# A change to a kernel

A Trainium2 kernel in Tile. Each change is traced through the code before it is run; then its result is given, and at the end why.

## The inputs

From the reference program:

~~~python
D_MODEL = 1024
BATCH = 1
SEQ = 512
DEPTH = 2
CHUNK = 64
Q_BLOCK = 128
CONV_DIM = D_MODEL // 2
CONV_WIDTH = 3
HG_HEADS = 4
HG_DK = 128
HG_DV = (D_MODEL // 2) // HG_HEADS
HG_FDIM = HG_HEADS * HG_DK
HG_WIDTH = HG_HEADS * HG_DV
SB_HEADS = 16
SB_HEAD_DIM = D_MODEL // SB_HEADS
SB_WIDTH = SB_HEADS * SB_HEAD_DIM
D_FF = 4 * D_MODEL
N_EVEN = (DEPTH + 1) // 2
N_ODD = DEPTH // 2
AB_IN = 3 * CONV_DIM + 2 * HG_FDIM + 2 * HG_WIDTH
AB_MIX = CONV_DIM + HG_WIDTH
AB_SPLITS = [CONV_DIM, 2 * CONV_DIM, 3 * CONV_DIM,
             3 * CONV_DIM + HG_FDIM, 3 * CONV_DIM + 2 * HG_FDIM,
             3 * CONV_DIM + 2 * HG_FDIM + HG_WIDTH]
EPS = 1e-6
kernel_name = "hybrid_chunk_causal_conv_hgrn2_stickbreak"
_drawn_inputs = setup_inputs
def setup_inputs(seed: int = 0) -> dict:
    key = jax.random.key(seed)
    ks = jax.random.split(key, 20)
    nrm = lambda k, shape, s: jax.random.normal(k, shape, jnp.float32) * s
    gain = lambda k, shape: 1.0 + 0.02 * jax.random.normal(k, shape, jnp.float32)
    return {
        "x": nrm(ks[0], (BATCH, SEQ, D_MODEL), 1.0),
        "c": nrm(ks[1], (BATCH, D_MODEL), 1.0),
        "ada_w": nrm(ks[2], (DEPTH, D_MODEL, 6 * D_MODEL), 0.5 * D_MODEL ** -0.5),
        "ada_b": nrm(ks[3], (DEPTH, 6 * D_MODEL), 0.02),
        "norm_mix": gain(ks[4], (DEPTH, D_MODEL)),
        "norm_mlp": gain(ks[5], (DEPTH, D_MODEL)),
        "w_in_ab": nrm(ks[6], (N_EVEN, D_MODEL, AB_IN), D_MODEL ** -0.5),
        "conv_w": nrm(ks[7], (N_EVEN, CONV_WIDTH, CONV_DIM), CONV_WIDTH ** -0.5),
        "hg_norm": gain(ks[8], (N_EVEN, HG_WIDTH)),
        "lb_logits": nrm(ks[9], (DEPTH + 1, HG_FDIM), 0.1),
        "w_out_ab": nrm(ks[10], (N_EVEN, AB_MIX, D_MODEL), AB_MIX ** -0.5),
        "w_qkv": nrm(ks[11], (N_ODD, D_MODEL, 3 * SB_WIDTH), D_MODEL ** -0.5),
        "q_norm": gain(ks[12], (N_ODD, SB_HEAD_DIM)),
        "k_norm": gain(ks[13], (N_ODD, SB_HEAD_DIM)),
        "w_out_c": nrm(ks[14], (N_ODD, SB_WIDTH, D_MODEL), SB_WIDTH ** -0.5),
        "mlp_w1": nrm(ks[15], (DEPTH, D_MODEL, D_FF), D_MODEL ** -0.5),
        "mlp_w2": nrm(ks[16], (DEPTH, D_FF, D_MODEL), D_FF ** -0.5),
    }
def setup_inputs(seed=0):
    import zlib
    import numpy as np
    out = dict(_drawn_inputs(seed))
    spreads = {}
    factors = {'norm_mix': 4.766,
     'norm_mlp': 25.162,
     'hg_norm': 178.758,
     'lb_logits': 7.009,
     'q_norm': 200.0,
     'k_norm': 200.0,
     'w_qkv': 8.0,
     'w_out_c': 8.0}
    for name, (base, spread) in spreads.items():
        noise = np.random.default_rng([zlib.crc32(name.encode()), seed]).standard_normal(out[name].shape)
        drawn = base * np.exp(spread * noise) if base else spread * noise
        out[name] = __import__('jax').numpy.asarray(drawn.astype(out[name].dtype))
    for name, factor in factors.items():
        out[name] = (out[name] * factor).astype(out[name].dtype)
    return out
~~~

## The kernel

This version passes the check below. Parts that the changes do not touch are left out, as marked.

~~~python
import heapq
import math
import numpy as np
import concourse.bass as bass
from concourse import mybir
F32 = mybir.dt.float32
F32R = mybir.dt.float32r
PAT = mybir.dt.bfloat16
BF16 = mybir.dt.bfloat16
I32 = mybir.dt.int32
U8 = mybir.dt.uint8
AF = mybir.ActivationFunctionType
ALU = mybir.AluOpType
PSUM = bass.MemoryType.PSUM
P = 128
T = 512
NT = 8
EPS = 1e-6
RK = -1024.0 / 27.0
RN = -2.0
S_NMIX, S_NMLP, S_ADAB, S_CONV, S_HGN, S_LB, S_QN, S_KN, S_END = 0, 16, 32, 128, 140, 144, 156, 157, 158
C_ID, C_O32, C_HS, C_SEL4, C_KEEP = 0, 128, 160, 192, 320
C_SEL, C_LVL, C_NEG, C_END = 320, 832, 1280, 1408
ORDER0 = "x0 x1 x2 x3 x4 x5 x6 x7 a0 b0 w0 a1 b1 w1 a2 b2 w2 a3 b3 w3 a4 b4 w4 a5 b5 w5 a6 b6 w6 a7 b7 w7"
NSQ, NHALF = 5, 1
SHIFT1, SCALE1, GATE1, SHIFT2, SCALE2, GATE2 = range(6)
def constants():
    c = np.zeros((P, C_END), np.float32)
    c[:, C_ID:C_ID + P] = np.eye(P)
    c[:, C_O32:C_O32 + 32] = 1.0 / 128
    for j in range(2):
        c[64 * j:64 * j + 64, C_HS + 16 * j:C_HS + 16 * j + 16] = 1.0 / 64
        c[j:4:2, C_SEL4 + 64 * j:C_SEL4 + 64 * j + 64] = 1.0
    for g in range(4):
        c[32 * g, C_SEL + g * P:C_SEL + g * P + 64] = 1.0
        c[32 * g + 16, C_SEL + g * P + 64:C_SEL + (g + 1) * P] = 1.0
    s = np.arange(P)[:, None]
    t = np.arange(P)[None, :]
    for i in range(7):
        m = 1 << i
        full = (s // (2 * m) == t // (2 * m)) & (s % (2 * m) < m)
        c[:, C_LVL + 64 * i:C_LVL + 64 * (i + 1)] = full[:, np.arange(P) % (2 * m) >= m]
    c[:, C_NEG:C_NEG + P] = np.where(t >= s, 1e30, 0.0)
    return c
class Handle:
    def __init__(self, ring=None, t=None):
        self.ring, self.t, self.root, self.birth = ring, t, self, None
        self.writer, self.readers, self.users, self.end = None, [], 0, 0.0
    def parts(self, n=2):
        return [Part(self) for _ in range(n)]
class Part:
    def __init__(self, root):
        self.root, self.writer, self.readers = root, None, []
    @property
    def t(self):
        return self.root.t
class Ring:
    def __init__(self, make, n):
        self.make, self.slots, self.at, self.gate = make, [None] * n, 0, None
    def new(self):
        return Handle(self)
class Op:
    def __init__(self, eng, dur, fn, prio, at, lat):
        self.eng, self.dur, self.fn, self.prio, self.ready, self.lat = eng, dur, fn, prio, at, lat
        self.succ, self.pending, self.handles, self.births, self.placed = [], 0, [], [], False
class Graph:
    LAT, SELF = 0.3, 0.07
    def __init__(self, **free):
        self.ops, self.free = [], free
    def op(self, eng, dur, fn, r=(), w=(), prio=1, at=-9.0, lat=None, after=()):
        o = Op(eng, dur, fn, prio, at, self.LAT if lat is None else lat)
        deps = list(after)
        for h in r:
            if h.writer is not None:
                deps.append(h.writer)
        for h in w:
            deps += h.readers
            if h.writer is not None:
                deps.append(h.writer)
            elif h.root.birth is not None:
                deps.append(h.root.birth)
            elif h.root.ring is not None:
                o.births.append(h.root)
                h.root.birth = o
# ... lines 85 to 94 left out
    def wait(self, o, deps):
        for d in dict.fromkeys(deps):
            if d is not o:
                d.succ.append(o)
                o.pending += 1
    def chain(self, ops):
        for a, b in zip(ops, ops[1:]):
            self.wait(b, [a])
    def start_of(self, o, free):
        t, taken = max(free, o.ready), {}
        for h in o.births:
# ... lines 106 to 108 left out
            taken[h.ring] = k + 1
            old = h.ring.slots[(h.ring.at + k) % len(h.ring.slots)]
            if old is not None:
                if old.users:
# ... lines 113 to 115 left out
    def run(self):
        free, cands, left = self.free, {}, len(self.ops)
        for i, o in enumerate(self.ops):
            o.seq = i
            if not o.pending:
                cands.setdefault(o.eng, []).append(o)
        while left:
            best = None
            for eng, os in cands.items():
                at = [(t, o) for o in os for t in [self.start_of(o, free.get(eng, 0.0))] if t is not None]
                if at:
                    t0 = min(t for t, o in at)
                    t, o = min(((t, o) for t, o in at if t <= t0 + 1e-6), key=lambda c: (c[1].prio, c[1].seq))
                    if best is None or t < best[0]:
                        best = t, o
            if best is None:
                raise RuntimeError("no op can be placed")
            t, o = best
            cands[o.eng].remove(o)
            for h in o.births:
                r = h.ring
                r.slots[r.at] = h
                h.t = r.make(r.at)
                r.at = (r.at + 1) % len(r.slots)
            o.fn()
            o.placed = True
            free[o.eng] = end = t + o.dur
            for h in o.handles:
                h.users -= 1
                h.end = max(h.end, end)
            for d in o.succ:
                d.ready = max(d.ready, end + (o.lat if d.eng != o.eng else self.SELF if o.eng != "PE" else 0.0))
                d.pending -= 1
                if not d.pending:
                    cands.setdefault(d.eng, []).append(d)
            left -= 1
def act_us(n, psum=False, column=False):
    return 0.094 + n * 0.000833 - 0.042 * psum + 0.093 * column
def dve_us(n):
    return 0.068 + n * 0.00104
def trunk(tc, x_d, c_d, rep_d, small_d, const_d, ada_d, ws_d, win_d, wv_d, woab_d, w1_d, w2_d, wqk_d, wvc_d, woc_d, out_d):
# ... lines 157 to 160 left out
    def pool(name, space=None, stack=es):
        kw = {} if space is None else {"space": space}
        return stack.enter_context(tc.tile_pool(name=name, bufs=1, reuse_waits="tile", **kw))
    base = pool("base")
    wp = pool("wp")
    x = [base.tile([P, T], F32, name=f"x{i}", tag=f"x{i}") for i in range(NT)]
    small = base.tile([P, S_END], F32, name="small")
    cons = base.tile([P, C_KEEP], F32, name="cons")
    modr = base.tile([P, 96], F32, name="modr")
    modc = base.tile([P, 96], F32, name="modc")
    gsc = base.tile([P, 32], F32, name="gsc")
    lb = base.tile([P, 12], F32, name="lb")
    sel = base.tile([P, 512], F32R, name="sel")
    idb = base.tile([P, P], BF16, name="idb")
    negb = base.tile([P, P], BF16, name="negb")
    lvl = base.tile([P, 7 * 64], U8, name="lvl")
    ident = cons[:, C_ID:C_ID + P]
    ones = base.tile([P, P], F32, name="ones")
    o32 = cons[:, C_O32:C_O32 + 32]
    hs = cons[:, C_HS:C_HS + 32]
    sel4 = base.tile([4, P], F32R, name="sel4")
    def halves():
        return (slice(0, 256), slice(256, 512))
    H = halves()
    L0, L1, L2, TN = 8.0, 3.0, 2.5, 2.0
    FULL = slice(0, 512)
    def raw_w(src):
        raw = wp.tile([P, 1024], F32, name="wraw", tag="raw", bufs=3)
        sync.dma_start(raw, src)
        return raw
    def split_w(raw):
        hi = wp.tile([P, 1024], F32R, name="whi", tag="whi", bufs=4)
        act.copy(hi, raw)
        lo = wp.tile([P, 1024], F32R, name="wlo", tag="wlo", bufs=4)
        dve.tensor_tensor(lo, raw, hi.bitcast(F32), op=ALU.subtract)
        return hi, lo
    def load_w(src):
        return split_w(raw_w(src))
    def mm3(ps, w, wc, h, hs, start, stop):
        whi, wlo = w[0][:, wc], w[1][:, wc]
        pe.matmul(ps, whi, h[0][:, hs], start=start, stop=False)
        pe.matmul(ps, whi, h[1][:, hs], start=False, stop=False)
        pe.matmul(ps, wlo, h[0][:, hs], start=False, stop=stop)
    def ks(k):
        return slice(k * P, (k + 1) * P)
    def split(t_, hi, lo, sl=FULL):
        act.copy(hi[:, sl], t_[:, sl])
        dve.tensor_tensor(lo[:, sl], t_[:, sl], hi[:, sl].bitcast(F32), op=ALU.subtract)
    def rsqrt(ms, m, c, y):
        dve.tensor_scalar(m, ms, EPS, None, op0=ALU.add)
        rsqrt_of(m, c, y)
    def rsqrt_of(m, c, y):
        dve.tensor_scalar(y.bitcast(I32), m.bitcast(I32), -0.5, 1597463007.0, op0=ALU.mult, op1=ALU.add)
        dve.tensor_tensor(c, y, y, op=ALU.mult)
        dve.tensor_tensor(c, c, m, op=ALU.mult)
        dve.scalar_tensor_tensor(c, c, -10.0 / 3, c, op0=ALU.add, op1=ALU.mult)
        dve.scalar_tensor_tensor(y, c, 5.0, y, op0=ALU.add, op1=ALU.mult)
        dve.tensor_tensor(c, y, y, op=ALU.mult)
        dve.tensor_tensor(c, c, m, op=ALU.mult)
        dve.scalar_tensor_tensor(y, c, -64.0 / 3, y, op0=ALU.add, op1=ALU.mult)
        return y
    LS = 2.0 ** -44
    eps_b = base.tile([P, 1], F32, name="eps_b")
    ls_b = base.tile([P, 1], F32, name="ls_b")
    def rsqrt_act(ms, a, y):
        act.activation(a, ms, AF.Ln, scale=LS, bias=eps_b)
        act.activation(y, a, AF.Exp, scale=-0.5, bias=ls_b)
        rsqrt_step(ms, a, y)
    def rsqrt_step(ms, a, y):
        dve.scalar_tensor_tensor(a, ms, EPS, y, op0=ALU.add, op1=ALU.mult)
        dve.tensor_tensor(a, a, y, op=ALU.mult)
        dve.scalar_tensor_tensor(y, a, -3.0, y, op0=ALU.add, op1=ALU.mult)
    def log_exp_tables():
        tc.keep_in_program_order(act.preload_act_table_set("natural_log_exp_and_others"))
    adap_s = ExitStack()
    adap = pool("adap", stack=adap_s)
    mx_s = ExitStack()
    mp = pool("mix", stack=mx_s)
    mps_s = ExitStack()
    mps = pool("mps", PSUM, mps_s)
    def acc():
        return mps.tile([P, T], F32, name="acc", tag="acc", bufs=4)
    def lv():
        return mps.tile([P, T], F32, name="lv", tag="lv", bufs=2)
    def misc():
        return mps.tile([P, T], F32, name="misc", tag="misc", bufs=2)
    sacc = [acc() for _ in range(4)] + [lv() for _ in range(2)]
    msp = [misc()[:, :256] for _ in range(2)]
    sacc += [misc() for _ in range(2)]
    cb = adap.tile([P, 1024], F32, name="cb")
    start_s = ExitStack()
    start_s.enter_context(tc.manual_schedule(engines={mybir.EngineType.PE, mybir.EngineType.DVE, mybir.EngineType.Activation,
                                                      mybir.EngineType.SP}))
    dve.memset(eps_b, LS * EPS)
    dve.memset(ls_b, 0.5 * math.log(LS))
    dve.memset(ones, 1.0 / 1024)
    log_exp_tables()
    c8 = mp.tile([8, P], F32, name="c8")
    s8 = mp.tile([8, P], F32, name="s8")
    rep8 = mp.tile([8, 1024], F32, name="rep8", tag="Ft")
    lg = [small[:, S_LB + 4 * r:S_LB + 4 * r + 4] for r in range(3)]
    mx, ex, rs = lb[:, 8:12], base.tile([P, 12], F32, name="lbe"), lb[:, 4:8]
    gain = adap.tile([P, 32], F32, name="gain")
    adb = adap.tile([P, 96], F32, name="adb")
    def prepare_columns():
        dve.tensor_scalar(gain, small[:, S_NMIX:S_NMIX + 32], 1.0 / RN, None, op0=ALU.mult)
        dve.tensor_copy(adb, small[:, S_ADAB:S_ADAB + 96])
        for l in range(2):
            for v in (SCALE1, SCALE2):
                c = adb[:, l * 48 + v * 8:l * 48 + v * 8 + 8]
                dve.tensor_scalar(c, c, 1.0, None, op0=ALU.add)
    def lower_bound():
        dve.tensor_tensor(mx, lg[0], lg[1], op=ALU.max)
        dve.tensor_tensor(mx, mx, lg[2], op=ALU.max)
        for r in range(3):
            dve.tensor_tensor(ex[:, 4 * r:4 * r + 4], lg[r], mx, op=ALU.subtract)
        act.activation(ex, ex, AF.Exp)
        dve.tensor_tensor(rs, ex[:, 0:4], ex[:, 4:8], op=ALU.add)
        dve.tensor_tensor(rs, rs, ex[:, 8:12], op=ALU.add)
        dve.reciprocal(rs, rs)
        dve.tensor_tensor(lb[:, 0:4], ex[:, 0:4], rs, op=ALU.mult)
        dve.tensor_scalar(lb[:, 4:8], lb[:, 0:4], -1.0, 1.0, op0=ALU.mult, op1=ALU.add)
    def late_constants():
        act.dma_start(cons, const_d[:, :C_KEEP])
        ctmp = [wp.tile([P, 1024], F32, name="ctmp", tag="raw", bufs=3) for _ in range(2)]
        act.dma_start(ctmp[0][:, :640], const_d[:, C_SEL:C_SEL + 640])
        act.dma_start(ctmp[1][:, :448], const_d[:, C_SEL + 640:C_END])
        act.copy(sel, ctmp[0][:, 0:512])
        act.copy(sel4, cons[0:4, C_SEL4:C_SEL4 + P])
        act.copy(lvl[:, 0:P], ctmp[0][:, 512:640])
        act.copy(lvl[:, P:7 * 64], ctmp[1][:, 0:320])
        act.copy(negb, ctmp[1][:, 320:448])
        act.copy(idb, ident)
    def ada_dot(l, v, f, raw):
        scr = adap.tile([P, 1024], BF16, name="ascr", tag="ascr", bufs=1)
        col = l * 48 + v * 8 + f
        dve.tensor_tensor_reduce(out=scr, in0=raw, in1=cb, scale=1.0, scalar=0.0, op0=ALU.mult, op1=ALU.add,
                                 accum_out=modr[:, col:col + 1])
    def ada_piece(l, v, f):
        ada_dot(l, v, f, raw_w(ada_d[l, v, f]))
    def ada_done(l, v, f0, f1):
        c0, c1 = l * 48 + v * 8 + f0, l * 48 + v * 8 + f1
        if v in (SCALE1, SCALE2):
            o = l * 16 + (0 if v == SCALE1 else 8)
            g = (8 if v == SCALE2 else 0) * 2 + l * 8
            o0, o1 = o + f0, o + f1
            dve.tensor_tensor(gsc[:, o0:o1], modr[:, c0:c1], adb[:, c0:c1], op=ALU.add)
            dve.tensor_tensor(gsc[:, o0:o1], gsc[:, o0:o1], gain[:, g + f0:g + f1], op=ALU.mult)
        else:
            dve.tensor_tensor(modc[:, c0:c1], modr[:, c0:c1], adb[:, c0:c1], op=ALU.add)
    def mcol(l, v, f):
        c = l * 48 + v * 8 + f
        return modc[:, c:c + 1]
# ... lines 314 to 318 left out
    def background(n):
        for _ in range(min(n, len(todo))):
            l, v, f = todo.pop(0)
            ada_piece(l, v, f)
            if f == 7:
                ada_done(l, v, 0, 8)
    hT = [None] * NT
    def new_h():
        for i in range(NT):
            hT[i] = (base.tile([P, T], F32R, name=f"hh{i}", tag=f"hh{i}"), base.tile([P, T], F32R, name=f"hl{i}", tag=f"hl{i}"))
    def h_tile(i, y, sl, l, which, ysl):
        t_ = base.tile([P, T], F32, name="nt", tag="nt", bufs=2)
        g = l * 16 + which * 8 + i
        sh = mcol(l, SHIFT1 if which == 0 else SHIFT2, i)
        dve.scalar_tensor_tensor(t_[:, sl], x[i][:, sl], gsc[:, g:g + 1], y[:, ysl], op0=ALU.mult, op1=ALU.mult)
        act.activation(hT[i][0][:, sl], t_[:, sl], AF.Identity, bias=sh)
        dve.scalar_tensor_tensor(hT[i][1][:, sl], t_[:, sl], sh, hT[i][0][:, sl].bitcast(F32), op0=ALU.add, op1=ALU.subtract)
    class Norm:
        def __init__(self, l, which, direct):
            self.l, self.which, self.direct = l, which, direct
            self.acc, self.begun, self.sq = None, set(), {}
        def add(self, o, sl):
            hs = [h for h in H if sl.start <= h.start < sl.stop]
            if o not in self.direct and not self.begun.intersection(h.start for h in hs):
                if self.acc is None:
                    self.acc = base.tile([P, T], F32, name="nss", tag="nss")
                self.begun.update(h.start for h in hs)
                act.activation(self.acc[:, sl], x[o][:, sl], AF.Square)
                return
            q = base.tile([P, T], F32, name="nsq", tag="nsq", bufs=2)
            act.activation(q[:, sl], x[o][:, sl], AF.Square)
            if o in self.direct:
                for h in hs:
# ... lines 352 to 354 left out
        def finish(self, ps, hf):
            sl = H[hf]
            parts = [self.acc] + [self.sq[o, sl.start] for o in self.direct]
            for i, q in enumerate(parts):
                pe.matmul(ps, ones, q[:, sl], start=(i == 0), stop=(i == len(parts) - 1))
            a = base.tile([P, 256], F32, name="na", tag="na")
            y = base.tile([P, 256], F32, name="ny", tag="ny", bufs=2)
            rsqrt_act(ps, a, y)
            for i in range(NT):
                h_tile(i, y, sl, self.l, self.which, slice(0, 256))
    def x_add(o, ps, sl, l, v):
        dve.scalar_tensor_tensor(x[o][:, sl], ps, mcol(l, v, o), x[o][:, sl], op0=ALU.mult, op1=ALU.add)
    new_h()
    def start():
        S = Graph(SP=1.65, ACT=1.9, DVE=0.95)
        H_ = Handle
        def on(eng, us, fn, r=(), w=(), prio=0, **kw):
            return S.op(eng, us, fn, r, w, prio, **kw)
        def on_dve(n, *a, **kw):
            return on("DVE", dve_us(n), *a, **kw)
        def on_act(n, *a, psum=False, column=False, **kw):
            return on("ACT", act_us(n, psum, column), *a, **kw)
        def load(us, tile_, src, h, eng=sync, **kw):
            return on("SP", us, lambda: eng.dma_start(tile_() if callable(tile_) else tile_, src), (), (h,), lat=0.95, **kw)
        hx, hc, hs8, hrep, hsm = [H_() for _ in range(NT)], H_(), H_(), H_(), H_()
        loads = []
        def load_x(i):
            loads.append(load(0.73, x[i], x_d[i], hx[i]))
        raws, whis, wlos = [Ring(lambda k, n=n, dt=dt, b=b: wp.tile([P, 1024], dt, name=n, tag=n, bufs=b), b)
                            for n, dt, b in (("raw", F32, 3), ("whi", F32R, 4), ("wlo", F32R, 4))]
        er = {v: Ring(lambda k, v=v: mp.tile([P, 1024], F32, name="eraw", tag=f"y{2 * k + (v == SHIFT1)}"), 2) for v in (SCALE1, SHIFT1)}
        nts = Ring(lambda k: base.tile([P, T], F32, name="nt", tag="nt", bufs=2), 2)
        ews, ws = {}, {}
        def load_e(v, f):
            h = ews[v, f] = er[v].new()
            loads.append(load(1.46, lambda: h.t, ada_d[0, v, f], h))
        def load_s(f, src=None):
            h = ws[f] = raws.new()
            loads.append(load(1.46, lambda: h.t, ws_d[f] if src is None else src, h))
        loads.append(load(0.5, c8, c_d, hc))
        loads.append(load(0.5, rep8, rep_d, hrep))
        loads.append(load(0.3, small, small_d, hsm, eng=act))
        for what in ORDER0.split():
            if what[0] == "x":
                load_x(int(what[1]))
            elif what[0] == "w":
                load_s(int(what[1]))
            else:
                load_e(SCALE1 if what[0] == "a" else SHIFT1, int(what[1]))
        load_s(8, wv_d[0])
        on_act(128, lambda: act.activation(s8, c8, AF.Exp, scale=-1.0), (hc,), (hs8,))
        on("DVE", 1.3, lambda: (dve.tensor_scalar(s8, s8, 1.0, None, op0=ALU.add), dve.reciprocal(s8, s8),
                                dve.tensor_tensor(s8, s8, c8, op=ALU.mult)), (hc,), (hs8,))
        hcb, hps = H_().parts(), [H_() for _ in range(8)]
        for j in range(2):
            on("PE", 1.72, lambda j=j: [pe.matmul(sacc[j][:, ks(k)], rep8[:, ks(4 * j + k)], s8, start=(k == 0), stop=(k == 3),
                                                  skip_group_check=True) for k in range(4)], (hs8, hrep), (hps[j],))
            on_dve(T, lambda j=j: dve.tensor_copy(cb[:, j * T:j * T + T], sacc[j]), (hps[j],), (hcb[j],))
        hcol = H_()
        on_dve(300, prepare_columns, (hsm,), (hcol,), 3)
        sqa, hsq = base.tile([P, T], F32, name="nss", tag="nss"), H_()
        sqs = Ring(lambda k: base.tile([P, T], F32, name="nsq", tag="nsq", bufs=2), 2)
        parts = [(sqa, hsq)]
        for i in range(NT):
            if i == 0:
                on_act(T, lambda: act.activation(sqa, x[0], AF.Square), (hx[0],), (hsq,))
            elif i < NSQ:
                q = sqs.new()
                on_act(T, lambda i=i, q=q: act.activation(q.t, x[i], AF.Square), (hx[i],), (q,))
                on_dve(T, lambda q=q: dve.tensor_tensor(sqa, sqa, q.t, op=ALU.add), (q, hsq), (hsq,))
            else:
                t_, q = mp.tile([P, 2, T], F32, name="sqt", tag=("F2", "Q2", "A", "Kt")[i - NSQ])[:, 0], H_()
                on_act(T, lambda i=i, t_=t_: act.activation(t_, x[i], AF.Square), (hx[i],), (q,))
                parts.append((t_, q))
        hm = [H_() for _ in range(2)]
        for n, (t_, q) in enumerate(parts):
            for hf, sl in enumerate(H):
                on("PE", 0.43, lambda n=n, t_=t_, hf=hf, sl=sl: pe.matmul(msp[hf], ones, t_[:, sl], start=(n == 0),
                                                                          stop=(n == len(parts) - 1)), (q,), (hm[hf],))
        a0 = mp.tile([P, T], F32, name="a0", tag="u0")
        y0 = mp.tile([P, 2, T], F32, name="y0", tag="Qt")[:, 0]
        ha, hy = [H_() for _ in range(2)], [H_() for _ in range(2)]
        for hf, sl in enumerate(H):
            on_act(256, lambda hf=hf, sl=sl: act.activation(a0[:, sl], msp[hf], AF.Ln, scale=LS, bias=eps_b), (hm[hf],), (ha[hf],),
                   psum=True, column=True)
            on_act(256, lambda sl=sl: act.activation(y0[:, sl], a0[:, sl], AF.Exp, scale=-0.5, bias=ls_b), (ha[hf],), (hy[hf],),
                   column=True)
            on_dve(1140, lambda hf=hf, sl=sl: rsqrt_step(msp[hf], a0[:, sl], y0[:, sl]), (hm[hf],), (ha[hf], hy[hf]))
        order = []
        for k in range(NT):
            hsc, hsh = H_(), H_()
            for v, h in ((SCALE1, hsc), (SHIFT1, hsh)):
                e = ews[v, k]
                on_dve(1024, lambda v=v, e=e, k=k: ada_dot(0, v, k, e.t), (e, *hcb), (h,), 1)
            on_dve(8, lambda k=k: dve.scalar_tensor_tensor(gsc[:, k:k + 1], modr[:, 8 + k:9 + k], adb[:, 8 + k:9 + k], gain[:, k:k + 1],
                                                           op0=ALU.add, op1=ALU.mult), (hcol,), (hsc,), 1)
            on_dve(8, lambda k=k: dve.tensor_tensor(modc[:, k:k + 1], modr[:, k:k + 1], adb[:, k:k + 1], op=ALU.add), (hcol,), (hsh,), 1)
            t_, hh_, hl_ = nts.new(), [H_() for _ in range(2)], [H_() for _ in range(2)]
            tp_ = t_.parts()
            cuts = [(hf, sl, (hf,)) for hf, sl in enumerate(H)] if k < NHALF else [(0, FULL, (0, 1))]
            for hf, sl, fs in cuts:
                n = sl.stop - sl.start
                on_dve(n + 54, lambda k=k, t_=t_, sl=sl: dve.scalar_tensor_tensor(
                    t_.t[:, sl], x[k][:, sl], gsc[:, k:k + 1], y0[:, sl], op0=ALU.mult, op1=ALU.mult),
                    (hx[k], hsc, *[hy[f] for f in fs]), [tp_[f] for f in fs], 0)
                on_act(n, lambda k=k, t_=t_, sl=sl: act.activation(hT[k][0][:, sl], t_.t[:, sl], AF.Identity, bias=modc[:, k:k + 1]),
                       (hsh, *[tp_[f] for f in fs]), [hh_[f] for f in fs], 0, column=True)
# ... lines 462 to 464 left out
            w = weights_of(S, on_act, on_dve, ws[k], whis.new(), wlos.new())
            for n, (wi, hi_) in enumerate(((0, 0), (1, 0), (0, 1))):
                h = hl_ if hi_ else hh_
                if k == NT - 1:
                    break
                for hf, sl, fs in cuts if not hi_ else [(0, FULL, (0, 1))]:
                    order.append(on("PE", 8 * 0.000417 * (sl.stop - sl.start), lambda k=k, wi=wi, hi_=hi_, sl=sl, w=w: [pe.matmul(
                        sacc[j][:, sl], w[wi].t[:, ks(j)], hT[k][hi_][:, sl], start=(k == 0 and wi == 0 and hi_ == 0 and sl.start == 0),
                        stop=False, skip_group_check=True) for j in range(8)], (w[wi], *[h[f] for f in fs]), hps, 1))
            else:
                continue
            for j in range(8):
                order.append(on("PE", 0.64, lambda k=k, j=j, w=w: [pe.matmul(
                    sacc[j], w[wi].t[:, ks(j)], hT[k][hi_], start=False, stop=(hi_ == 1), skip_group_check=True)
                    for wi, hi_ in ((0, 0), (1, 0), (0, 1))], (*w, *hh_, *hl_), (hps[j],), 1))
        wv0 = weights_of(S, on_act, on_dve, ws[8], whis.new(), wlos.new())
        S.chain(order)
        S.chain(loads)
        S.run()
        return wv0[0].t, wv0[1].t
    def weights_of(S, on_act, on_dve, raw, hi, lo):
        on_act(1024, lambda: act.copy(hi.t, raw.t), (raw,), (hi,), 1)
        on_dve(1024, lambda: dve.tensor_tensor(lo.t, raw.t, hi.t.bitcast(F32), op=ALU.subtract), (raw, hi), (lo,), 1)
        return hi, lo
# ... lines 489 to 492 left out
    order_s = ExitStack()
    order_s.enter_context(tc.manual_schedule(engines={mybir.EngineType.PE}))
    clk, heap, count = [0.0], [], [0]
    def later(delay, fn):
        count[0] += 1
        heapq.heappush(heap, (clk[0] + delay, count[0], fn))
    def run_due(t):
        clk[0] = max(clk[0], t)
        heapq.heappop(heap)[2]()
    def run(gen):
        for dt in gen:
            clk[0] += dt
            while heap and heap[0][0] <= clk[0]:
                run_due(0.0)
    def flush():
        while heap:
            run_due(heap[0][0])
    def steps(gen):
        def go():
            for d in gen:
                later(d, go)
                return
        go()
    Ft = mp.tile([P, 2, T], F32, name="Ft", tag="Ft")
    Qt = mp.tile([P, 2, T], F32, name="Qt", tag="Qt")
    silu = [None] * 4
    def do_hf(ps, F_, j, h):
        act.activation(F_[:, j], ps, AF.Sigmoid)
        dve.tensor_scalar(F_[:, j], F_[:, j], lb[:, 4 + h:5 + h], lb[:, h:h + 1], op0=ALU.mult, op1=ALU.add)
    def do_hg(ps, h):
        silu[h] = mp.tile([P, T], F32, name=f"silu{h}", tag=f"silu{h}")
        act.activation(silu[h], ps, AF.Sigmoid)
        dve.tensor_tensor(silu[h], ps, silu[h], op=ALU.mult)
    act.copy(Qt[:, 0], sacc[0])
    dve.tensor_copy(Qt[:, 1], sacc[1])
    for j in range(2):
        do_hf(sacc[2 + j], Ft, j, j)
    F2 = mp.tile([P, 2, T], F32, name="F2", tag="F2")
    Q2 = mp.tile([P, 2, T], F32, name="Q2", tag="Q2")
    for j in range(2):
        do_hf(sacc[4 + j], F2, j, 2 + j)
    for j in range(2):
        act.copy(Q2[:, j], sacc[6 + j])
    vt = [mp.tile([P, T], F32, name=f"vt{t}", tag=f"vt{t}") for t in range(4)]
    def v_g():
# ... lines 538 to 554 left out
    def lin(i, use, *args):
        ps = acc()
        w = load_w(win_d[i])
        for k in range(NT):
            mm3(ps, w, ks(k), hT[k], FULL, k == 0, k == NT - 1)
            yield 0.64
        use(ps, *args)
    osb = [None] * 4
    def hgrn_pair(hp, F_, Q_):
        K_ = mp.tile([P, 2, T], F32, name="Kt", tag="Kt")
# ... lines 565 to 568 left out
        A = mp.tile([P, 2, T], F32, name="A", tag="A")
        A2 = [mp.tile([P, 768], F32, name=f"A2{j}", tag=f"A2{j}") for j in range(2)]
# ... lines 571 to 578 left out
        def level(i, m):
            ps = lv()
            for j in range(2):
                for c in range(4):
                    qs = Q_[:, j, ks(c)].rearrange("p (n two m) -> p n two m", two=2, m=m)[:, :, 1, :]
                    o_ = ps[:, (4 * j + c) * 64:(4 * j + c + 1) * 64].rearrange("p (n m) -> p n m", m=m)
                    pe.matmul(o_, K_[:, j, ks(c)], qs, start=True, stop=True)
            mask = lvl[:, 64 * i:64 * (i + 1)].rearrange("p (n m) -> p n m", m=m)
            av = A.rearrange("p a (c n two m) -> p (a c) n two m", c=4, two=2, m=m)[:, :, :, 1, :]
            pv = ps.rearrange("p (a n m) -> p a n m", a=8, m=m)
            dve.copy_predicated(av, mask.unsqueeze(1).broadcast_to([P, 8, 64 // m, m]), pv)
            clk[0] += 1.7
# ... lines 591 to 595 left out
        for i in range(1, 9):
# ... lines 597 to 603 left out
            if i < 8:
                nt = mp.tile([P, n], F32, name=f"T{n}", tag=f"T{n}")
# ... lines 606 to 624 left out
        for j in range(2):
# ... lines 626 to 633 left out
            for c in range(2):
                seq.append((po[:, 256:512], vh[c], A2[j][:, 256 + c * 256:512 + c * 256]))
            for n_, (o_, l_, r_) in enumerate(seq):
                pe.matmul(o_, l_, r_, start=(n_ == 0), stop=(n_ == len(seq) - 1), skip_group_check=True)
            osb[h] = mp.tile([P, T], F32, name=f"osb{h}", tag=f"osb{h}")
            act.copy(osb[h], po)
            clk[0] += 2.1
        steps(o_norm() if hp else hgrn_pair(1, F2, Q2))
    y = [None] * NT
    def o_norm():
        yield 2.0
        rows = misc()
        for h in range(4):
            q = base.tile([P, T], F32, name="nsq", tag="nsq", bufs=2)
            act.activation(q, osb[h], AF.Square)
            pe.matmul(rows[32 * h:32 * h + 32], o32, q, start=True, stop=True)
            clk[0] += 0.2
            yield 0.8
        mc = mp.tile([P, 2, T], F32, name="mc", tag="Kt")
        e = mp.tile([P, 2, T], F32, name="e", tag="Ft")[:, 0]
        rsqrt(rows, mc[:, 0], mc[:, 1], e)
        ehl = mp.tile([P, 2, T], F32R, name="ehl", tag="Qt")
        split(e, ehl[:, 0], ehl[:, 1])
        yield 12.0
        for h in range(4):
# ... lines 659 to 662 left out
            hgn = base.tile([P, 1], F32, name=f"hgn{h}")
            dve.tensor_scalar(hgn, small[:, S_HGN + h:S_HGN + h + 1], 1.0 / RK, None, op0=ALU.mult)
            dve.scalar_tensor_tensor(osb[h], osb[h], hgn, bc, op0=ALU.mult, op1=ALU.mult)
            dve.tensor_tensor(osb[h], osb[h], silu[h], op=ALU.mult)
            yh = mp.tile([P, T], F32R, name="ybh", tag=f"vt{h}")
            if h == 0:
                yl01 = mp.tile([P, 2, T], F32R, name="ybl", tag="A")
            yl = yl01[:, h] if h < 2 else mp.tile([P, T], F32R, name="ybl", tag=f"A2{h - 2}")
# ... lines 671 to 679 left out
    def conv(i):
        p3 = []
        for r in range(3):
            yield from lin(4 + 3 * i + r, p3.append)
            background(1)
            if r == 0:
                cv = mp.tile([P, T], F32, name="cv", tag="cv", bufs=2)
                act.copy(cv, p3[0])
            elif r == 1:
                u = mp.tile([P, T + 2], F32, name="u", tag="u")
                pool_e.memset(u[:, 0:2], 0.0)
                dve.tensor_tensor(u[:, 2:T + 2], p3[1], cv, op=ALU.mult)
                cw = [small[:, S_CONV + 4 * r + i:S_CONV + 4 * r + i + 1] for r in range(3)]
                dve.tensor_scalar(cv, u[:, 2:T + 2], cw[2], None, op0=ALU.mult)
                dve.scalar_tensor_tensor(cv, u[:, 1:T + 1], cw[1], cv, op0=ALU.mult, op1=ALU.add)
                dve.scalar_tensor_tensor(cv, u[:, 0:T], cw[0], cv, op0=ALU.mult, op1=ALU.add)
        dve.tensor_tensor(cv, p3[2], cv, op=ALU.mult)
        yy = mp.tile([P, 2, T], F32R, name="yy", tag=f"y{i}")
# ... lines 698 to 705 left out
    nrm = Norm(0, 1, (5, 6, 7))
    order = (4, 5, 6, 7, 0, 1, 2, 3)
    def proj(os, w, sl):
        ps = [acc()[:, :sl.stop - sl.start] for _ in os]
        for part in (order[:4], order[4:]):
            for i, o in enumerate(os):
                for k in part:
                    mm3(ps[i], w[i], ks(k), y[k], sl, k == order[0], k == order[-1])
                    yield 0.00125 * (sl.stop - sl.start)
        for i, o in enumerate(os):
            x_add(o, ps[i], sl, 0, GATE1)
            nrm.add(o, sl)
# ... lines 718 to 720 left out
    for hf in range(2):
# ... lines 722 to 731 left out
    def acc(n=T):
        bank[0] += 1
        b = (bank[0] - 1) % 8
        return pp.tile([P, T], F32, name=f"b{b}", tag=f"b{b}")[:, :n]
    def mlp(l, last, hp, head):
        hid = [None] * 16
        def relu2(j, ps):
            hid[j] = (hp.tile([P, T], F32R, name="hidh", tag=f"hidh{j}"), hp.tile([P, T], F32R, name="hidl", tag=f"hidl{j}"))
            r = hp.tile([P, T], F32, name="relu", tag="relu", bufs=2)
            act.activation(r, ps, AF.Relu)
            s_ = hp.tile([P, T], F32, name="relu2", tag="relu2", bufs=2)
            act.activation(s_, r, AF.Square)
            split(s_, *hid[j])
        nrm = Norm(1, 0, (5, 6, 7)) if not last else None
# ... lines 746 to 783 left out
    def mlp_head(l, nin, hp):
        w = [load_w(w1_d[l, j]) for j in range(3)]
        later(TN, lambda: nin.finish(acc(256), 1))
        hid = [(hp.tile([P, T], F32R, name="hidh", tag=f"hidh{j}"), hp.tile([P, T], F32R, name="hidl", tag=f"hidl{j}"))
               for j in range(3)]
        def head(hf):
            ps = [acc(256) for _ in range(3)]
            for k in range(NT):
                for j in range(3):
                    mm3(ps[j], w[j], ks(k), hT[k], H[hf], k == 0, k == NT - 1)
                yield 0.96
            for j in range(3):
                r = hp.tile([P, T], F32, name="relu", tag="relu", bufs=2)
                act.activation(r[:, :256], ps[j], AF.Relu)
                s_ = hp.tile([P, T], F32, name="relu2", tag="relu2", bufs=2)
                act.activation(s_[:, H[hf]], r[:, :256], AF.Square)
                split(s_, *hid[j], H[hf])
        run(head(0))
# ... lines 802 to 809 left out
    order_s.close()
    order_s.enter_context(tc.manual_schedule(engines={mybir.EngineType.PE, mybir.EngineType.DVE, mybir.EngineType.Activation,
                                                      mybir.EngineType.SP}))
    at_s, ap = ExitStack(), None
    G = Graph(SP=-9.0)
    def ring(where, shape, dt, name, n=1):
        return Ring(lambda k: (where() if callable(where) else where).tile(shape, dt, name=name, tag=name, bufs=n), n)
    def bank_ring(bs):
        r = Ring(lambda k: pp.tile([P, T], F32, name=f"b{bs[k]}", tag=f"b{bs[k]}"), len(bs))
        for k, b in enumerate(bs):
            if b in banks:
                r.slots[k] = tail[banks[b]]
        return r
# ... lines 823 to 830 left out
    def in_ap(shape, dt, name, n=1):
        r = ring(lambda: ap, shape, dt, name, n)
        ap_rings.append(r)
        return r
# ... lines 835 to 843 left out
    def h_parts(tiles):
        ps = [(hi.parts(), lo.parts()) for hi, lo in tiles]
        return [[(hi[hf], lo[hf]) for hi, lo in ps] for hf in range(2)]
    hh = h_parts([[Handle(t=t_) for t_ in hl] for hl in hT])
    def on_act(n, fn, r, w, prio=1, psum=False, column=False, **kw):
        return G.op("ACT", act_us(n, psum, column), fn, r, w, prio, **kw)
    def on_dve(n, fn, r, w, prio=1, **kw):
        return G.op("DVE", dve_us(n), fn, r, w, prio, **kw)
    def on_pe(dur, fn, r, w, prio=0, **kw):
        return G.op("PE", dur, fn, r, w, prio, **kw)
    kg = base.tile([P, 1], F32, name="kg")
    dve.tensor_scalar(kg, small[:, S_QN:S_QN + 1], 0.125 / (RK * RK), None, op0=ALU.mult)
    dve.tensor_tensor(kg, kg, small[:, S_KN:S_KN + 1], op=ALU.mult)
    UNITS = ((1, 0), (2,), (3,))
    def spans_of(i):
        spans, off = [], 0
        for b in UNITS[i]:
            spans.append((b, off, P * (b + 1)))
            off += P * (b + 1)
        return spans, off
    pats = []
    def open_attention():
# ... lines 866 to 869 left out
        pat, at = ap.tile([P, 2560], PAT, name="pat"), 0
# ... lines 871 to 879 left out
    loads = []
    def weights(src):
        raw, hi, lo = raws.new(), whis.new(), wlos.new()
        loads.append(G.op("SP", 1.5, lambda: sync.dma_start(raw.t, src), (), (raw,), 1, lat=2.1))
        on_act(1024, lambda: act.copy(hi.t, raw.t), (raw,), (hi,), 1)
        on_dve(1024, lambda: dve.tensor_tensor(lo.t, raw.t, hi.t.bitcast(F32), op=ALU.subtract), (raw, hi), (lo,), 1)
        return hi, lo
    def mm3h(ps, cut, w, wc, hs_, hs, start, stop, n, **kw):
        h = hs_[0]
        def fn():
            mm3(cut(ps.t), (w[0].t, w[1].t), wc, (h[0].t, h[1].t), hs, start, stop)
        return on_pe(3 * (n * 0.000417 + 0.002), fn, w + tuple(a for h_ in hs_ for a in h_), (ps,), 1, **kw)
    class NormTasks:
        def __init__(self, direct, acc=None, begun=()):
            self.direct, self.acc, self.sq, self.begun = direct, (acc or ring(base, [P, T], F32, "nss").new()).parts(), {}, set(begun)
        def add(self, o, hf):
            sl, acc = H[hf], self.acc[hf]
            if o in self.direct or hf in self.begun:
                q = nsqs.new()
                on_act(256, lambda: act.activation(q.t[:, sl], x[o][:, sl], AF.Square), (xh[o, hf],), (q,), 0)
                if o in self.direct:
                    self.sq[o, hf] = q
                else:
                    on_dve(256, lambda: dve.tensor_tensor(acc.t[:, sl], acc.t[:, sl], q.t[:, sl], op=ALU.add), (q, acc), (acc,), 0)
                return
            self.begun.add(hf)
            on_act(256, lambda: act.activation(acc.t[:, sl], x[o][:, sl], AF.Square), (xh[o, hf],), (acc,), 0)
    def finish(parts, hf, l, which, table, at=-9.0):
        sl, ps, a, y = H[hf], miscs.new(), nass.new(), nys.new()
        for i, q in enumerate(parts):
# ... lines 910 to 926 left out
    QQ, KK, kraw, sqs, rq, oT, vs = {}, {}, {}, {}, {}, {}, {}
# ... lines 928 to 942 left out
    def k_evict(p, ps, cut, sl):
        n = sl.stop - sl.start
        if sl.start == 0:
            kraw[p] = kraws.new()
        sq = sqs[p, 1, sl.start] = nsqs.new()
        on_act(n, lambda: act.copy(kraw[p].t[:, sl], cut(ps.t)), (ps,), (kraw[p],), 0, psum=True)
        on_act(n, lambda: act.activation(sq.t[:, sl], cut(ps.t), AF.Square), (ps,), (sq,), 0, psum=True)
# ... lines 950 to 953 left out
        sl, n = slice(P * bs[0], P * bs[-1] + P), P * len(bs)
# ... lines 955 to 958 left out
        def flip():
            for b in bs:
                pe.transpose(col.t[:, 64 * b:64 * b + 64], row.t[64:, ks(b)], ident[64:, 64:])
# ... lines 962 to 966 left out
    def qk_norm(p):
# ... lines 968 to 975 left out
        def flip():
            for b in range(4):
                pe.transpose(tr.t[0:4, ks(b)], yt.t[:, 4 * b:4 * b + 4].bitcast(F32), ident)
# ... lines 979 to 983 left out
        for j in range(2):
            me, other = slice(64 * j, 64 * j + 64), slice(64 - 64 * j, 128 - 64 * j)
            K_ = stks.new()
# ... lines 987 to 993 left out
        z, om, be = [zts.new() for _ in range(2)], oms.new(), bes.new()
        K_, Q_, y, ny = KK[p], QQ[p], rq[p][2], rq[p][3]
        def logits(j):
            for b, off, n in spans:
                zz, kk = z[j].t[:, off:off + max(256, n)], K_[j].t[:, :max(256, n)]
                pe.matmul(zz, Q_[j].t[:, 0, ks(b)], kk, start=(off == 0), stop=False, skip_group_check=True)
                pe.matmul(zz, Q_[j].t[:, 1, ks(b)], kk, start=False, stop=False, skip_group_check=True)
                pe.matmul(z[j].t[:, off + P * b:off + n], idb, negb, start=False, stop=True, skip_group_check=True)
# ... lines 1002 to 1014 left out
    def unit_t(om, be, i):
        spans, nn = spans_of(i)
        for j in range(2):
            tp = zts.new()
            def flip(j=j, tp=tp):
                for b, off, n in spans:
                    for c in range(b + 1):
                        o_ = off + P * c
                        pe.transpose(tp.t[:, o_:o_ + P], be.t[:, j * nn + o_:j * nn + o_ + P], ident)
            on_pe(nn * 0.0009, flip, (be,), (tp,), 0)
            on_act(nn, lambda j=j, tp=tp: act.copy(om.t[:, j * nn:(j + 1) * nn], tp.t[:, :nn]), (tp,), (om,), 2, psum=True)
# ... lines 1026 to 1032 left out
        def products():
            first = [True, True]
            for b, off, n in spans:
                for c in range(b + 1):
                    for j in range(2):
                        orow = slice(64 * j, 64 * j + 64)
                        hcol = slice((vh + j) * 64, (vh + j + 1) * 64)
                        w0 = j * nn + off + P * c
                        pe.matmul(po.t[orow, P * b - t0:P * (b + 1) - t0], v.t[:, c, hcol], om.t[:, w0:w0 + P],
                                  start=first[j], stop=(c == b), skip_group_check=True)
                        first[j] = False
# ... lines 1044 to 1048 left out
    def qk_stream(p):
        ops = []
        for s in range(2):
            w, ps = weights(wqk_d[p, s]), accs.new()
            ops += [mm3h(ps, whole, w, ks(k), (hh[0][k], hh[1][k]), FULL, k == 0, k == NT - 1, T) for k in range(NT)]
            (k_evict if s else q_evict)(p, ps, whole, FULL)
        mean_squares(p, (0, 1, 2, 3), 0)
        qk_norm(p)
        return ops
# ... lines 1058 to 1065 left out
                    def fn(t=t, t2=t2, tt=tt, k=k, ps=ps):
                        o_ = ps.t[:, tt * 256:(tt + 1) * 256]
                        wc = slice((k % 4) * 256, (k % 4 + 1) * 256)
                        h_, l_ = [a.t[:, ks(t)] for a in h[t2][k]]
                        wh, wl = w[k // 4][0].t[:, wc], w[k // 4][1].t[:, wc]
                        pe.matmul(o_, h_, wh, start=(k == 0 and tt == 0), stop=False, skip_group_check=True)
                        pe.matmul(o_, h_, wl, start=False, stop=False, skip_group_check=True)
                        pe.matmul(o_, l_, wh, start=False, stop=(k == NT - 1), skip_group_check=True)
# ... lines 1074 to 1077 left out
    PARTS = ((0, 1), (2, 3, 4), (5, 6, 7))
    def wout(part, hf, w, norm=None):
        pairs, sl, ops = PARTS[part], FULL if hf is None else H[hf], []
# ... lines 1081 to 1093 left out
    def by_half(hf, n):
        return [(k, s) for k in range(NT) for s in range(n)] if hf == 0 else [(k, s) for s in range(n) for k in range(NT)]
    nt_ = NormTasks(nin.direct, Handle(t=nin.acc), range(2))
    hid = [tuple(Handle(t=t_) for t_ in hl) for hl in hk_t]
    order = []
    for hf in range(2):
# ... lines 1100 to 1109 left out
    for hf in range(2):
# ... lines 1111 to 1119 left out
    def units(*pairs):
        for p in pairs:
            for i in range(3):
                om, be = unit_z(p, i)
                unit_t(om, be, i)
                unit_a(om, p, i)
    def streams(names):
        for s_ in names.split():
            order.extend((v_stream if s_[0] == "v" else qk_stream)(int(s_[1])))
# ... lines 1129 to 1139 left out
    for hf in range(2):
# ... lines 1141 to 1146 left out
    def open_mlp():
        nonlocal h1
        at_s.close()
        h1 = pool("mlp1", stack=m_s1)
    used = [o for o in G.ops if any(h.ring in ap_rings for h in o.handles)]
    gate = G.op("HOST", 0.0, open_mlp, after=used)
    def in_h1(dt, name, n=1):
        r = ring(lambda: h1, [P, T], dt, name, n)
        r.gate = gate
        return r
# ... lines 1157 to 1159 left out
    for hf, sl in enumerate(H):
# ... lines 1161 to 1177 left out
    for hf in range(2):
# ... lines 1179 to 1186 left out
def _tiles(w, kt=8):
    k, m = w.shape
    return np.ascontiguousarray(w.reshape(k // P, P, m // P, P).transpose(2, 1, 0, 3).reshape(m // P, P, k))
def layout(i):
    f = {n: np.asarray(a) for n, a in i.items()}
    A = {}
# ... lines 1193 to 1203 left out
    sm[:, S_QN] = np.tile(f["q_norm"].reshape(64), 2)
    sm[:, S_KN] = np.tile(f["k_norm"].reshape(64), 2)
# ... lines 1206 to 1213 left out
    order = [24, 25, 26, 27]
# ... lines 1215 to 1219 left out
    A["w1"] = np.stack([_tiles(f["mlp_w1"][l]) for l in range(2)])
    w2 = f["mlp_w2"].reshape(2, 2, 2, 8, P, 8, P)
# ... lines 1222 to 1231 left out
def kernel(**inputs):
# ... lines 1233 to 1235 left out
    A = layout(inputs)
    nc = _bacc.Bacc("TRN2", target_bir_lowering=False, num_devices=1)
    arrays, args = {}, []
    for name, a in A.items():
        arrays[f"in_{name}"] = a
        args.append(nc.dram_tensor(f"in_{name}", a.shape, F32, kind="ExternalInput").ap())
    out = nc.dram_tensor("out_y", (NT, P, T), F32, kind="ExternalOutput").ap()
# ... lines 1243 to 1248 left out
~~~

## The check

Each version is built for the chip and then run in the instruction-level simulator with its race detector on. The run must end, and the outputs must be finite and agree with the reference within bounds. A version can fail by a data race, a semaphore race, a deadlock, NaN or inf, wrong values, a read of memory that it has not written, or a refusal by the build. The simulator fills memory that was never written with NaN and refuses most reads of bytes that still belong to an earlier tile. Tile gives a tile its slot at its first write; tiles of one tag take their slots in the order in which the code first writes them, while other ready work may be reordered; a deadlock over slots is found when the kernel is built. The race detector takes semaphore waits and drains, with what follows from them, as order. Queue order serves between TensorE's matmuls and transposes, except in the row-tile case below; on another engine it does not order a compute instruction's write after an earlier compute instruction's read, whatever the distance. It also counts as data races, when nothing orders them, two engines on one PSUM bank and 32-partition quadrant, reads included; two matmuls from different row tiles of one tiling mode into one bank and quadrant; and two Pool instructions in which different Q7 cores both read or both write the same 16 partitions, the cores being counted from each operand's start partition. A wait on an engine's compute instruction covers its earlier compute instructions. Most reads of SBUF or PSUM bytes last written under another tensor's name are refused, padding included.

## Change 1, to the kernel above

~~~diff
--- before.py
+++ after.py
@@ -21,8 +21,8 @@
 S_NMIX, S_NMLP, S_ADAB, S_CONV, S_HGN, S_LB, S_QN, S_KN, S_END = 0, 16, 32, 128, 140, 144, 156, 157, 158
 C_ID, C_O32, C_HS, C_SEL4, C_KEEP = 0, 128, 160, 192, 320
 C_SEL, C_LVL, C_NEG, C_END = 320, 832, 1280, 1408
-ORDER0 = "x0 x1 x2 x3 x4 x5 x6 x7 a0 b0 w0 a1 b1 w1 a2 b2 w2 a3 b3 w3 a4 b4 w4 a5 b5 w5 a6 b6 w6 a7 b7 w7"
-NSQ, NHALF = 5, 1
+ORDER0 = "x0 c x1 s x2 x3 x4 x5 x6 x7 a0 b0 w0 a1 b1 w1 a2 b2 w2 a3 b3 w3 a4 b4 w4 a5 b5 w5 a6 b6 w6 a7 b7 w7"
+NSQ, NHALF, WARM = 5, 1, 60
 SHIFT1, SCALE1, GATE1, SHIFT2, SCALE2, GATE2 = range(6)
 def constants():
     c = np.zeros((P, C_END), np.float32)
@@ -254,6 +254,8 @@
     dve.memset(eps_b, LS * EPS)
     dve.memset(ls_b, 0.5 * math.log(LS))
     dve.memset(ones, 1.0 / 1024)
+    zeros = mp.tile([P, T], BF16, name="zeros")
+    dve.memset(zeros, 0.0)
     log_exp_tables()
     c8 = mp.tile([8, P], F32, name="c8")
     s8 = mp.tile([8, P], F32, name="s8")
@@ -281,7 +283,6 @@
         dve.tensor_tensor(lb[:, 0:4], ex[:, 0:4], rs, op=ALU.mult)
         dve.tensor_scalar(lb[:, 4:8], lb[:, 0:4], -1.0, 1.0, op0=ALU.mult, op1=ALU.add)
     def late_constants():
-        act.dma_start(cons, const_d[:, :C_KEEP])
         ctmp = [wp.tile([P, 1024], F32, name="ctmp", tag="raw", bufs=3) for _ in range(2)]
         act.dma_start(ctmp[0][:, :640], const_d[:, C_SEL:C_SEL + 640])
         act.dma_start(ctmp[1][:, :448], const_d[:, C_SEL + 640:C_END])
@@ -391,17 +392,22 @@
         def load_s(f, src=None):
             h = ws[f] = raws.new()
             loads.append(load(1.46, lambda: h.t, ws_d[f] if src is None else src, h))
-        loads.append(load(0.5, c8, c_d, hc))
-        loads.append(load(0.5, rep8, rep_d, hrep))
-        loads.append(load(0.3, small, small_d, hsm, eng=act))
         for what in ORDER0.split():
-            if what[0] == "x":
+            if what == "c":
+                loads.append(load(0.5, c8, c_d, hc))
+                loads.append(load(0.5, rep8, rep_d, hrep))
+            elif what == "s":
+                loads.append(load(0.3, small, small_d, hsm))
+            elif what[0] == "x":
                 load_x(int(what[1]))
             elif what[0] == "w":
                 load_s(int(what[1]))
             else:
                 load_e(SCALE1 if what[0] == "a" else SHIFT1, int(what[1]))
         load_s(8, wv_d[0])
+        loads.append(load(0.46, cons, const_d[:, :C_KEEP], H_()))
+        for i in range(WARM):
+            on("PE", 0.22, lambda: pe.matmul(sacc[7], zeros[:, :P], zeros, start=True, stop=True), (), (), 9, at=1.0)
         on_act(128, lambda: act.activation(s8, c8, AF.Exp, scale=-1.0), (hc,), (hs8,))
         on("DVE", 1.3, lambda: (dve.tensor_scalar(s8, s8, 1.0, None, op0=ALU.add), dve.reciprocal(s8, s8),
                                 dve.tensor_tensor(s8, s8, c8, op=ALU.mult)), (hc,), (hs8,))
~~~

### Trace

1. The hunks, in order.
 - `ORDER0` gains the tokens "c" and "s", and `WARM` = 60 is added.
 - `zeros`, a [128, 512] BF16 tile, is added to pool `mp` under its own tag, with a `dve.memset`.
 - `late_constants` loses the `act.dma_start` of `cons`.
 - In `start()`, the loads of `c8`, `rep8` and `small` move behind x0 and x1. `small` moves from the ACT queue to the sync queue.
 - A `cons` load is appended after `load_s(8)`, with a throwaway handle.
 - 60 PE ops are added that write `sacc[7]` (PSUM, tag `misc`) from `zeros`, with `r=()`, `w=()`, prio 9, `at=1.0`.

2. Tokens. The loop tests `what == "c"` and `what == "s"` before `what[0] == "x"`, so neither falls through to the else branch and its `int(what[1])`. The handles `hc`, `hrep` and `hsm` are created earlier. `S.chain(loads)` orders the new sequence. The consumers `s8`, the `rep8` matmuls and `prepare_columns` name those handles, so the graph emits them after the loads. This closes.

3. `cons`. Who writes it before the first read? `sync.dma_start(cons, ...)` is emitted inside `S.run()`. The printed readers are `act.copy(sel4, cons[0:4, ...])` and `act.copy(idb, ident)` in `late_constants`, then `o32` in `o_norm` and the later transposes. Nothing printed inside `start()` reads `cons`; the norm there uses `ones`. The call of `late_constants` falls in lines left out, so its place relative to `start()` is not visible. If it follows, Tile tracks the DMA to the ACT read and no wait is lost. The throwaway `H_()` affects only the host-side ordering. No fault is shown here.

4. `zeros`. It takes 512 × 2 = 1024 bytes per partition. The total of `mp` cannot be formed from the printed lines (several `T{n}` tags and others are hidden), so no space verdict is drawn. The memset covers the whole tile and is emitted before `start()`, so every warm matmul reads written bytes after a tracked dependency. As operands, `zeros[:, :P]` is 128 columns stationary and `zeros` is 512 columns moving, both BF16. The output is [128, 512] fp32, exactly one 2 KiB bank. This is legal.

5. Accumulation in `sacc[7]`. Each warm matmul has `start=True`, and the Trainium skill's PSUM page says that clears the bank's bits and overwrites. The first projection matmul (k=0, wi=0, hi_=0, first half) also has `start=True`, so the zeros do no numerical harm if the bank is really the same tile throughout.

6. Which bank is that? The allocations are `msp = [misc()[:, :256] for _ in range(2)]`, then `sacc += [misc() for _ in range(2)]`. The tag `misc` has `bufs=2`. So four tiles share two slots: msp[0], msp[1], sacc[6] and sacc[7]. The eight banks are 4 `acc` + 2 `lv` + 2 `misc`, so there is no third slot to spare.

7. Before the change, the first writes come in this order: msp[0] and msp[1] by the norm matmuls, then sacc[6] and sacc[7] by the k=0 projection once the norm is finished. The projection needs `hT[0]`, which needs `y0`, which comes from `rsqrt_step` on msp. By then both msp tiles have had their last reader, so the two slots free up. That reuse relies on the order of first writes.

8. After the change, when is sacc[7] first written? PE is not in `Graph(SP=1.65, ACT=1.9, DVE=0.95)`, so it starts at 0.0. The warm ops have no dependencies and `ready` 1.0, so `start_of` gives 1.0, with no births to delay it. The other PE ops cannot be ready then. x0's load runs 1.65 to 2.38, c8's 2.38 to 2.88, and with `lat=0.95` the exp starts no sooner than 3.83. The norm matmuls need squares of x tiles that have not even arrived. Prio 9 matters only among ops that can start at the same time, so the first warm matmul is placed at 1.0 as the first PE op. By 2.98 about nine are placed, back to back at 0.22.

9. Slots follow. The warm matmul is the first write of any `misc` tile, so sacc[7] takes one slot. The tile stays live until its last accessor, `act.copy(Q2[:, j], sacc[6 + j])` with j=1, after the whole projection. One slot is left for msp[0], msp[1] and sacc[6].

10. Can msp[0] and msp[1] pass through that one slot in turn? The norm loop runs `for n ...: for hf ...`. The graph places n=0 hf=0 first (lowest seq). n=1 hf=0 depends on `hm[0]`'s writer, while n=0 hf=1 became ready together with n=0 hf=0 and has a lower seq than n=1 hf=0, so it goes next. The PE program order is therefore msp[0] n=0, msp[1] n=0, then msp[0] n=1, and so on over the four parts (`sqa` plus i = 5, 6, 7), possibly with warm matmuls in between.

11. The first write of msp[1] needs a slot. msp[0] holds one until `rsqrt_step(msp[0], ...)`, which needs msp[0]'s n=3 matmul, later on PE. sacc[7] holds the other until the projection ends, which needs `y0` from both msp tiles. Does PE have freedom to run msp[0]'s remaining matmuls first? `start_s` puts PE under `tc.manual_schedule`, so the code's order stands. PE waits at msp[1] for a release that only later PE instructions can bring about.

12. Would another order within the norm rescue it? Were msp[0] completed first and msp[1] second, the slot could pass on. Step 10 shows the interleaved order instead. The Python `Graph` cannot notice: `msp` and `sacc` are ordinary tiles with no `Ring`, so `start_of` never consults their slots. The cycle appears in Tile's own slot allocation, at build time.

13. Weighing. The token changes, the `cons` load and `zeros` show no failure on the printed lines. The early first write of sacc[7] upsets a two-slot tag on which two other tiles must be live together before it, and three live tiles cannot fit two slots. This does not depend on simulator timing. The forecast is a slot deadlock found during the build, before anything runs.

Verdict before the run: it deadlocks (chance of passing: 4 in 100).

### Result

The version deadlocked.

~~~text
DeadlockException: Deadlock detected!
Tile u_1481 (needed by I-1482, InstMemset from kernel.py::696) is waiting for a slot of tag 'u' (without tag= or offset=, a tile's tag is its name) of pool 'mix' (bufs=1); all of that tag's slots are held by u_1278.
Tile misc_99 (needed by I-216, InstMatmult from kernel.py::438) is waiting for a slot of tag 'misc' (without tag= or offset=, a tile's tag is its name) of pool 'mps' (bufs=2); all of that tag's slots are held by misc_101, misc_98.
Tile eraw_344 (needed by I-345, InstDMACopy from kernel.py::379) is waiting for a slot of tag 'y2' of pool 'mix' (bufs=1); all of that tag's slots are held by eraw_236.
If the tiles on a line above must be live at the same time, raise bufs= for their tag or give some of them another tag.
  line 1249, in kernel: with _tile.TileContext(nc) as tc:
~~~

## Trying a fix

Steps 8 to 11 found it: misc_101 is likely sacc[7], misc_98 msp[0], and misc_99 msp[1]. A repair needs a bank outside tag misc. sacc[4] already comes first in lv; writing hps[4] also keeps late warm matmuls from clearing its partial sums.

~~~diff
--- before.py
+++ after.py
@@ -407,10 +407,11 @@
         load_s(8, wv_d[0])
         loads.append(load(0.46, cons, const_d[:, :C_KEEP], H_()))
+        hps = [H_() for _ in range(8)]
         for i in range(WARM):
-            on("PE", 0.22, lambda: pe.matmul(sacc[7], zeros[:, :P], zeros, start=True, stop=True), (), (), 9, at=1.0)
+            on("PE", 0.22, lambda: pe.matmul(sacc[4], zeros[:, :P], zeros, start=True, stop=True), (), (hps[4],), 9, at=1.0)
         on_act(128, lambda: act.activation(s8, c8, AF.Exp, scale=-1.0), (hc,), (hs8,))
         on("DVE", 1.3, lambda: (dve.tensor_scalar(s8, s8, 1.0, None, op0=ALU.add), dve.reciprocal(s8, s8),
                                 dve.tensor_tensor(s8, s8, c8, op=ALU.mult)), (hc,), (hs8,))
-        hcb, hps = H_().parts(), [H_() for _ in range(8)]
+        hcb = H_().parts()
         for j in range(2):
             on("PE", 1.72, lambda j=j: [pe.matmul(sacc[j][:, ks(k)], rep8[:, ks(4 * j + k)], s8, start=(k == 0), stop=(k == 3),
~~~

Tag misc returns to its earlier order of first writes, and lv holds just sacc[4] and sacc[5] in two slots. The 60 warm matmuls and other PE work could last until about 21.1, past w0's arrival near 14.1; the handle puts them all before the projection. The y2 and u waits are likely downstream. Risks are the hidden total of pool mix with 1024 more bytes, and the unseen call of late_constants. Neither seems likely to fail. Chance of passing: 85 in 100.

The patched version passed the check.

The run shows that the build orders its instructions and the outputs agree; it ran nothing on a chip. Moving the bank cures the deadlock. The handle was not tested alone; it gives up warm matmuls in the projection's gaps. `sacc[5]` with `hps[5]` would serve too. "A repair needs a bank outside tag misc" is too strict: warm matmuls 256 columns wide into `msp[0]`, with `hm[0]` in `w`, would also keep the order of first writes in `misc`, though they would all come before the norm matmuls of `msp[0]` (not run). "w0's arrival near 14.1" is its load's end; with `lat=0.95` its readers count from about 15.0.

## Why change 1 failed

Tile gives a tile its slot at its first write, and under `manual_schedule` a blocked PE write holds back every later one. In the original kernel no early write touched sacc[7], so msp[0] and msp[1] took the two slots of `misc` first and gave them up after `rsqrt_step`.

On a chip. The build stops while the instructions are being ordered, so no program exists and nothing reaches a chip.

The trace in hindsight. The forecast was right. Steps 6 and 8 to 11 decided it.

Step 1 says the `c8`, `rep8` and `small` loads move "behind x0 and x1"; only `small` does, since "c" stands between x0 and x1.

Step 5 says "no numerical harm if the bank is really the same tile throughout". That condition is too weak: each warm matmul has `start=True`, `w=()` and prio 9, and nothing orders the 60 × 0.22 = 13.2 µs of them before the projection, so one placed during it could wipe the partial sums in sacc[7] (not run). The patched version gives them `hps[4]`, which the first projection matmul also writes, so the graph places them all before it.

Step 7's "both msp tiles have had their last reader" is unproven: of the two `hy` handles, the first half of k=0 waits only on `hy[0]`.

Step 8's times for c8 are off: `S.chain(loads)` adds `SELF` = 0.07 between two loads, so c8's load runs 2.45 to 2.95 and the exp starts no sooner than 3.90. The conclusion of the step stands.

To carry over. When an early write is added to a tile whose tag has fewer slots than tiles, redo the order of first writes for that tag, and check that the tiles which must be live together still find slots in the fixed engine order.
